# RWKV scan step: block-diagonal layout in persistent PSUM banks, state carry on the tensor engine, and paced issue of the next batch's inversion

A Trainium2 kernel in Tile, reviewed for correctness before it was run.

## The reference

~~~python
import math
import jax, jax.numpy as jnp
from jax import lax
import numpy as np
D_MODEL = 1024
BATCH = 1
SEQ = 1024
DEPTH = 2
HEAD_DIM = 64
N_HEADS_A = 8
N_HEADS_B = 8
N_KV_HEADS_B = 2
DILATED_BRANCHES = ((128, 1), (512, 4), (2048, 16))
WINDOW_B = 128
REL_BUCKETS = 32
REL_MAX_DIST = 1024
N_REL_HEADS = N_HEADS_A + N_HEADS_B
D_ATTN_IN = (3 * N_HEADS_A + N_HEADS_B + 2 * N_KV_HEADS_B) * HEAD_DIM
D_ATTN_OUT = (N_HEADS_A + N_HEADS_B) * HEAD_DIM
RWKV_HEAD = 64
RWKV_HEADS = D_MODEL // RWKV_HEAD
DECAY_LORA = 64
AAA_LORA = 64
GATE_LORA = 128
D_FF = 4 * D_MODEL
N_ATTN_LAYERS = (DEPTH + 1) // 2
N_RWKV_LAYERS = DEPTH // 2
NORM_EPS = 1e-6
GN_EPS = 64e-5
NEG_INF = -1e30
kernel_name = 'hybrid_dilated_swa_rwkv7_encoder'
F32 = jnp.float32
def rms_norm(x, g):
    x32 = x.astype(F32)
    y = x32 * lax.rsqrt(jnp.mean(x32 * x32, axis=-1, keepdims=True) + NORM_EPS)
    return (y * g.astype(F32)).astype(x.dtype)
def t5_bucket(rel):
    nb = REL_BUCKETS // 2
    max_exact = nb // 2
    bucket = jnp.where(rel > 0, nb, 0)
    n = jnp.abs(rel)
    nf = jnp.maximum(n, 1).astype(F32)
    large = max_exact + (jnp.log(nf / max_exact) / math.log(REL_MAX_DIST / max_exact)
                         * (nb - max_exact)).astype(jnp.int32)
    large = jnp.minimum(large, nb - 1)
    return bucket + jnp.where(n < max_exact, n, large)
def band_rel_bias(table_h, block, dilation):
    i = jnp.arange(block)[:, None]
    j = jnp.arange(3 * block)[None, :]
    bucket = t5_bucket((j - block - i) * dilation)
    return jnp.transpose(table_h[bucket], (2, 0, 1))
def banded_attention(q, k, v, bias, radius, block, sink=None):
    nB, H, G, L, hd = q.shape
    nb = -(-L // block)
    pad = nb * block - L
    qb = jnp.pad(q, [(0, 0)] * 3 + [(0, pad), (0, 0)]).reshape(nB, H, G, nb, block, hd)
    def windows(t):
        tb = jnp.pad(t, [(0, 0)] * 3 + [(block, block + pad), (0, 0)]).reshape(nB, H, G, nb + 2, block, hd)
        return jnp.concatenate([tb[:, :, :, :-2], tb[:, :, :, 1:-1], tb[:, :, :, 2:]], axis=-2)
    kb, vb = windows(k), windows(v)
    valid = jnp.pad(jnp.ones((L,), bool), (block, block + pad)).reshape(nb + 2, block)
    valid = jnp.concatenate([valid[:-2], valid[1:-1], valid[2:]], axis=-1)
    rel = jnp.arange(3 * block)[None, :] - block - jnp.arange(block)[:, None]
    mask = (jnp.abs(rel) <= radius)[None] & valid[:, None, :]
    s = jnp.einsum('bhgnqd,bhgnkd->bhgnqk', qb, kb).astype(F32) * (hd ** -0.5)
    s = s + bias.astype(F32)[None, :, None, None]
    s = jnp.where(mask, s, NEG_INF)
    m = jnp.max(s, axis=-1)
    if sink is not None:
        sink_b = sink.astype(F32)[None, :, None, None, None]
        m = jnp.maximum(m, sink_b)
    p = jnp.exp(s - m[..., None])
    denom = jnp.sum(p, axis=-1)
    if sink is not None:
        denom = denom + jnp.exp(sink_b - m)
    o = jnp.einsum('bhgnqk,bhgnkd->bhgnqd', p, vb.astype(F32)) / denom[..., None]
    lse = m + jnp.log(denom)
    o = o.reshape(nB, H, G, nb * block, hd)[..., :L, :]
    lse = lse.reshape(nB, H, G, nb * block)[..., :L]
    return o, lse
def dilated_attention(q, k, v, table_a):
    nB, H, S, hd = q.shape
    outs, lses = [], []
    for window, dil in DILATED_BRANCHES:
        radius = window // 2 // dil
        def split(t):
            return t.reshape(nB, H, S // dil, dil, hd).transpose(0, 1, 3, 2, 4)
        bias = band_rel_bias(table_a, radius, dil)
        o, lse = banded_attention(split(q), split(k), split(v), bias, radius, radius)
        outs.append(o.transpose(0, 1, 3, 2, 4).reshape(nB, H, S, hd))
        lses.append(lse.transpose(0, 1, 3, 2).reshape(nB, H, S))
    wts = jax.nn.softmax(jnp.stack(lses), axis=0)
    return jnp.einsum('rbhs,rbhsd->bhsd', wts, jnp.stack(outs))
def window_gqa(q, k, v, sink, table_b):
    rep = N_HEADS_B // N_KV_HEADS_B
    k = jnp.repeat(k, rep, axis=1)
    v = jnp.repeat(v, rep, axis=1)
    bias = band_rel_bias(table_b, WINDOW_B, 1)
    o, _ = banded_attention(q[:, :, None], k[:, :, None], v[:, :, None], bias, WINDOW_B, WINDOW_B, sink)
    return o[:, :, 0]
def attention_mixer(h, w_in, sink, w_out, rel_table):
    nB, S, _ = h.shape
    proj = h @ w_in
    sizes = [N_HEADS_A * HEAD_DIM] * 3 + [N_HEADS_B * HEAD_DIM, N_KV_HEADS_B * HEAD_DIM, N_KV_HEADS_B * HEAD_DIM]
    cuts = [int(c) for c in np.cumsum(sizes)[:-1]]
    qa, ka, va, qb, kb, vb = jnp.split(proj, cuts, axis=-1)
    def heads(t):
        return t.reshape(nB, S, -1, HEAD_DIM).transpose(0, 2, 1, 3)
    oa = dilated_attention(heads(qa), heads(ka), heads(va), rel_table[:, :N_HEADS_A])
    ob = window_gqa(heads(qb), heads(kb), heads(vb), sink, rel_table[:, N_HEADS_A:])
    o = jnp.concatenate([oa, ob], axis=1).astype(h.dtype)
    o = o.transpose(0, 2, 1, 3).reshape(nB, S, D_ATTN_OUT)
    return o @ w_out
def rwkv7_scan(r, w, k, v, kk, a):
    def step(state, inp):
        r_t, w_t, k_t, v_t, kk_t, a_t = inp
        sa = jnp.einsum('bhvk,bhk->bhv', state, -kk_t)
        state = (state * w_t[:, :, None, :] + sa[..., None] * (kk_t * a_t)[:, :, None, :]
                 + v_t[..., None] * k_t[:, :, None, :])
        return state, jnp.einsum('bhvk,bhk->bhv', state, r_t)
    nB, S, H, N = r.shape
    xs = tuple(jnp.moveaxis(t, 1, 0) for t in (r, w, k, v, kk, a))
    _, out = lax.scan(step, jnp.zeros((nB, H, N, N), F32), xs)
    return jnp.moveaxis(out, 0, 1)
def group_norm(o, gn_w, gn_b):
    mu = jnp.mean(o, axis=-1, keepdims=True)
    var = jnp.mean(jnp.square(o - mu), axis=-1, keepdims=True)
    y = (o - mu) * lax.rsqrt(var + GN_EPS)
    nB, S, H, N = o.shape
    return y.reshape(nB, S, H * N) * gn_w.astype(F32) + gn_b.astype(F32)
def rwkv7_mixer(h, mu_prev, mu_next, w_r, w_k, w_v, w_o, k_k, k_a, r_k, gn_w, gn_b,
                w0, w1, w2, a0, a1, a2, g1, g2):
    nB, S, D = h.shape
    H, N = RWKV_HEADS, RWKV_HEAD
    dx_p = jnp.pad(h, ((0, 0), (1, 0), (0, 0)))[:, :-1] - h
    dx_n = jnp.pad(h, ((0, 0), (0, 1), (0, 0)))[:, 1:] - h
    def mix(c):
        return h + dx_p * mu_prev[c] + dx_n * mu_next[c]
    def heads(t):
        return t.astype(F32).reshape(nB, S, H, N)
    xw, xa, xg = mix(1), mix(4), mix(5)
    r = mix(0) @ w_r
    k = mix(2) @ w_k
    v = mix(3) @ w_v
    kk = heads(k * k_k)
    kk = kk / jnp.maximum(jnp.sqrt(jnp.sum(kk * kk, axis=-1, keepdims=True)), 1e-12)
    rh, vh = heads(r), heads(v)
    dir_out = []
    for d in range(2):
        w_log = -jax.nn.softplus(-(w0[d] + jnp.tanh(xw @ w1[d]) @ w2[d])) - 0.5
        decay = jnp.exp(-jnp.exp(w_log.astype(F32)))
        a = jax.nn.sigmoid(a0[d] + (xa @ a1[d]) @ a2[d])
        g = jax.nn.sigmoid(xg @ g1[d]) @ g2[d]
        kd = heads(k * (1 + (a - 1) * k_a))
        ins = [rh, heads(decay), kd, vh, kk, heads(a)]
        if d == 1:
            ins = [jnp.flip(t, axis=1) for t in ins]
        o = rwkv7_scan(*ins)
        if d == 1:
            o = jnp.flip(o, axis=1)
        bonus = jnp.sum(rh * kd * r_k.astype(F32), axis=-1, keepdims=True) * vh
        dir_out.append((group_norm(o, gn_w, gn_b) + bonus.reshape(nB, S, D)) * g.astype(F32))
    y = dir_out[0] + dir_out[1]
    return y.astype(h.dtype) @ w_o
def setup_inputs(seed: int = 0) -> dict:
    key = jax.random.key(seed)
    ks = iter(jax.random.split(key, 40))
    def nrm(shape, scale):
        return scale * jax.random.normal(next(ks), shape, F32)
    NA, NR, D = N_ATTN_LAYERS, N_RWKV_LAYERS, D_MODEL
    return {
        'x': nrm((BATCH, SEQ, D), 1.0),
        'rel_table': nrm((REL_BUCKETS, N_REL_HEADS), 0.5),
        'norm_g': 1.0 + nrm((DEPTH, 4, D), 0.05),
        'attn_w_in': nrm((NA, D, D_ATTN_IN), D ** -0.5),
        'attn_sink': nrm((NA, N_HEADS_B), 0.5),
        'attn_w_out': nrm((NA, D_ATTN_OUT, D), D_ATTN_OUT ** -0.5),
        'rk_mu_prev': jax.random.uniform(next(ks), (NR, 6, D), F32, 0.0, 0.5),
        'rk_mu_next': jax.random.uniform(next(ks), (NR, 6, D), F32, 0.0, 0.5),
        'rk_w_r': nrm((NR, D, D), D ** -0.5),
        'rk_w_k': nrm((NR, D, D), D ** -0.5),
        'rk_w_v': nrm((NR, D, D), D ** -0.5),
        'rk_w_o': nrm((NR, D, D), D ** -0.5),
        'rk_k_k': 0.85 + nrm((NR, D), 0.05),
        'rk_k_a': 1.0 + nrm((NR, D), 0.05),
        'rk_r_k': nrm((NR, RWKV_HEADS, RWKV_HEAD), 0.1),
        'rk_gn_w': 1.0 + nrm((NR, D), 0.05),
        'rk_gn_b': nrm((NR, D), 0.02),
        'rk_w0': -2.0 + nrm((NR, 2, D), 1.0),
        'rk_w1': nrm((NR, 2, D, DECAY_LORA), D ** -0.5),
        'rk_w2': nrm((NR, 2, DECAY_LORA, D), 0.1 * DECAY_LORA ** -0.5),
        'rk_a0': nrm((NR, 2, D), 0.5),
        'rk_a1': nrm((NR, 2, D, AAA_LORA), D ** -0.5),
        'rk_a2': nrm((NR, 2, AAA_LORA, D), 0.5 * AAA_LORA ** -0.5),
        'rk_g1': nrm((NR, 2, D, GATE_LORA), D ** -0.5),
        'rk_g2': nrm((NR, 2, GATE_LORA, D), GATE_LORA ** -0.5),
        'mlp_w1': nrm((DEPTH, D, D_FF), D ** -0.5),
        'mlp_w2': nrm((DEPTH, D_FF, D), D_FF ** -0.5),
    }
def reference(x, rel_table, norm_g, attn_w_in, attn_sink, attn_w_out,
              rk_mu_prev, rk_mu_next, rk_w_r, rk_w_k, rk_w_v, rk_w_o, rk_k_k, rk_k_a, rk_r_k,
              rk_gn_w, rk_gn_b, rk_w0, rk_w1, rk_w2, rk_a0, rk_a1, rk_a2, rk_g1, rk_g2,
              mlp_w1, mlp_w2):
    h = x
    for layer in range(DEPTH):
        g = norm_g[layer]
        i = layer // 2
        u = rms_norm(h, g[0])
        if layer % 2 == 0:
            u = attention_mixer(u, attn_w_in[i], attn_sink[i], attn_w_out[i], rel_table)
        else:
            u = rwkv7_mixer(u, rk_mu_prev[i], rk_mu_next[i], rk_w_r[i], rk_w_k[i], rk_w_v[i], rk_w_o[i],
                            rk_k_k[i], rk_k_a[i], rk_r_k[i], rk_gn_w[i], rk_gn_b[i],
                            rk_w0[i], rk_w1[i], rk_w2[i], rk_a0[i], rk_a1[i], rk_a2[i], rk_g1[i], rk_g2[i])
        h = h + rms_norm(u, g[1])
        u = rms_norm(h, g[2])
        u = jnp.square(jax.nn.relu(u @ mlp_w1[layer])) @ mlp_w2[layer]
        h = h + rms_norm(u, g[3])
    return h
_drawn_inputs = setup_inputs
def setup_inputs(seed=0):
    import zlib
    import numpy as np
    out = dict(_drawn_inputs(seed))
    spreads = {}
    factors = {'attn_sink': 8.0, 'rk_gn_b': 5.948, 'rk_w1': 5.927, 'rk_w2': 6.125}
    for name, (base, spread) in spreads.items():
        noise = np.random.default_rng([zlib.crc32(name.encode()), seed]).standard_normal(out[name].shape)
        drawn = base * np.exp(spread * noise) if base else spread * noise
        out[name] = __import__('jax').numpy.asarray(drawn.astype(out[name].dtype))
    for name, factor in factors.items():
        out[name] = (out[name] * factor).astype(out[name].dtype)
    return out
~~~

## The kernel before

This version passed the check below.

Parts that the change does not touch are left out, as marked.

~~~python
import numpy as np
from contextlib import ExitStack
import concourse.bass as bass
import concourse.tile as tile
from concourse import mybir
F32 = mybir.dt.float32
F32R = mybir.dt.float32r
AF = mybir.ActivationFunctionType
ALU = mybir.AluOpType
AX = mybir.AxisListType
PSUM = bass.MemoryType.PSUM
DRAM = bass.MemoryType.DRAM
P = 128
T = 1024
D = 1024
FF = 4096
KT = D // P
TT = T // P
EPS = 1e-6
ACT_SET = "natural_log_exp_and_others"
def fsl(i, n):
    return slice(i * n, (i + 1) * n)
class Ctx:
    pass
def setup_consts(tc, ctx, ap):
    nc = tc.nc
    g = Ctx()
    cp = ctx.enter_context(tc.tile_pool(name="consts", bufs=1))
    g.ident = cp.tile([P, P], F32, name="ident")
    nc.sync.dma_start(out=g.ident, in_=ap["c_ident"])
    nc.scalar.preload_act_table_set(ACT_SET)
    g.mhalf = cp.tile([P, 1], F32, name="mhalf")
    nc.vector.memset(g.mhalf, -0.5)
    g.norm_g = ap["norm_g"]
    g.gcol = cp.tile([P, 2, 4, KT], F32, name="gcol")
    nc.sync.dma_start(out=g.gcol, in_=ap["norm_gT"])
    return g
def rstd_of(nc, g, pool, ms, name):
    r = pool.tile(list(ms.shape), F32, tag=name, name=name)
# ... lines 40 to 42 left out
def norm_feed(tc, g, es, grow, put, bank=None):
    nc = tc.nc
    sp = es.enter_context(tc.tile_pool(name="nf", bufs=2, side="right"))
    if bank is None:
        pp = es.enter_context(tc.tile_pool(name="nfp", bufs=2, space=PSUM, side="right"))
        bank = lambda: pp.tile([P, 512], F32, tag="pt", name="pt")
    grow_t = sp.tile([P, D], F32, name="ngrow", bufs=1)
    nc.gpsimd.dma_start(out=grow_t, in_=grow.partition_broadcast(P))
    def feed(tt, h):
        un = sp.tile([P, D], F32, tag="un", name="un")
        ss = sp.tile([P, 1], F32, tag="ss", name="ss")
# ... lines 54 to 62 left out
def split_u(tc, es, es_f, g, grow):
    nc = tc.nc
    pu = es.enter_context(tc.tile_pool(name="u", bufs=1, side="right"))
    uhi = pu.tile([P, KT, T], F32R, name="uhi")
    ulo = pu.tile([P, KT, T], F32R, name="ulo")
# ... lines 68 to 79 left out
class Seven:
    A = {1: (0, "+", 3), 2: (2, "+", 3), 3: (0,), 4: (3,), 5: (0, "+", 1), 6: (2, "-", 0), 7: (1, "-", 3)}
    B = {1: (0, "+", 3), 2: (0,), 3: (1, "-", 3), 4: (2, "-", 0), 5: (3,), 6: (0, "+", 1), 7: (2, "+", 3)}
    TO = {1: ((0, "+"), (3, "+")), 2: ((2, "+"), (3, "-")), 3: ((1, "+"), (3, "+")), 4: ((0, "+"), (2, "+")),
          5: ((0, "-"), (1, "+")), 6: ((3, "+"),), 7: ((0, "+"),)}
    ORDER = (2, 4, 5, 1, 3, 7, 6)
# ... lines 86 to 94 left out
def mlp_u(tc, g, es_t, es_u, es_f, grow):
    nc = tc.nc
    r = Ctx()
    pt = es_t.enter_context(tc.tile_pool(name="m_t2", bufs=1, side="right"))
    pu = es_u.enter_context(tc.tile_pool(name="m_u", bufs=1, side="right"))
    r.t = {2: tuple(pt.tile([P, 4, 512], F32R, name=f"t2{n}") for n in "hl")}
    u = r.u = pu.tile([P, KT, T], F32, name="u")
# ... lines 102 to 109 left out
class MlpPool:
    def __init__(self, tc, es):
        self.p = es.enter_context(tc.tile_pool(name="m_j", bufs=4))
        self.w = es.enter_context(tc.tile_pool(name="m_w", bufs=1))
        self.raw, self.ready = {}, []
    def x(self):
        return self.p.tile([P, 512], F32, tag="x", name="x", bufs=3)
    def parts(self):
        return [self.p.tile([P, 512], F32R, tag=n, name=n) for n in ("hi", "lo")]
    def load(self, nc, w1, p, pool):
        t = self.raw[p] = pool.tile([P, 2, T], F32, tag=f"w{2 + p % 2}", name="w1r", bufs=1)
# ... lines 121 to 126 left out
def mlp(tc, g, es_t, es_u, mu, mj, h_dram, w1, w2, grow, tail):
    nc = tc.nc
    NP = FF // P // 2
    dve, pool = nc.vector, nc.gpsimd
    with ExitStack() as es:
        dp = es.enter_context(tc.tile_pool(name="m_hd", bufs=1, space=DRAM))
        hd = [dp.tile([P, 2, T], F32, name=f"hd{p}") for p in range(NP)]
        pw = es.enter_context(tc.tile_pool(name="m_w3", bufs=1))
        p1 = es.enter_context(tc.tile_pool(name="m_p1", bufs=1))
        ps = [es.enter_context(tc.tile_pool(name=f"m_ps{i}", bufs=n, space=PSUM, side=s))
              for i, (n, s) in enumerate(((6, "left"), (2, "right")))]
        turn = [0]
        def pm():
            turn[0] += 1
            return ps[(turn[0] - 1) % 8 // 6].tile([P, 512], F32, tag="pm", name="pm")
        pools = {"h2": p1, "h3": p1, "w2": mj.w, "w3": pw}
        def raw(kind, i, name):
            return pools[f"{kind}{i}"].tile([P, 2, T], F32, tag=f"{kind}{i}", name=name)
        order = list(range(NP - 4, NP)) + list(range(NP - 4))
        hp, w2s = {}, {}
        HTAG = (2, 3, 0, 1, 4, 5, 2, 3, 0, 1, 4, 5, 0, 2, 3, 2)
# ... lines 148 to 155 left out
        def p2t(tag):
            return pools[tag].tile([P, 2, T], F32, tag=tag, name=tag, bufs=1)
# ... lines 158 to 160 left out
        def make_t(m):
            pl = es_p.enter_context(tc.tile_pool(name=f"m_t{m}", bufs=1))
            hi, lo = mu.t[m] = tuple(pl.tile([P, 4, 512], F32R, name=f"t{m}{n}") for n in "hl")
# ... lines 164 to 168 left out
        def run1(p, m, w):
# ... lines 170 to 175 left out
            if m in (2, 5):
                c[m] = p1.tile([P, 512], F32, tag=f"q{m}", name="q", bufs=2)
# ... lines 178 to 203 left out
        O = Seven.ORDER
# ... lines 205 to 209 left out
        def ahead1():
# ... lines 211 to 215 left out
            if todo and n >= 6 and n % 2 == 0:
                make_t(todo.pop(0))
                if not todo:
                    es_u.close()
                    px = es_t.enter_context(tc.tile_pool(name="m_px", bufs=1, side="right"))
# ... lines 221 to 230 left out
        p2 = es.enter_context(tc.tile_pool(name="m_p2", bufs=4))
# ... lines 232 to 236 left out
        acc = {i: p2.tile([P, 4, 512], F32, name=f"acc{i}", bufs=1) for i in range(4)}
        grow_t = p2.tile([P, D], F32, name="grow", bufs=1)
        nc.gpsimd.dma_start(out=grow_t, in_=grow.partition_broadcast(P))
        def prep2(s, m, c):
# ... lines 241 to 244 left out
            b = mj.parts() if s == 0 and m == 1 else [p2.tile([P, 512], F32R, tag=n, name=n) for n in ("bhi", "blo")]
            factor(nc, Seven.B[m], bb, lambda: p2.tile([P, 512], F32, tag="bx", name="bx", bufs=2), *b, pool, pool)
            return a, b
        steps2 = [(c, m, s) for c in range(len(cuts) - 1) for m in Seven.ORDER2 for s in range(cuts[c], cuts[c + 1])]
        NC = len(cuts) - 1
# ... lines 250 to 279 left out
        NL = NP - cuts[-1]
        fac = []
        for s in range(cuts[-1], NP):
            new = NL > 1 and s < NP - 1
            if new:
                t = [[[[None] * 2 for _ in range(2)] for _ in range(2)] for _ in range(2)]
                for f in range(2):
                    for h in range(2):
                        for k in range(2):
                            x = mj.parts() if k == 0 else [p2.tile([P, 512], F32R, tag=n, name=n) for n in ("bhi", "blo")]
                            for i in range(2):
                                t[k][i][f][h] = x[i]
            else:
                big = [[p2.tile([P, 2, T], F32R, tag=f"{k}{i}", name=f"{k}{i}r", bufs=1) for i in (4, 5)] for k in "hw"]
# ... lines 294 to 313 left out
        def sums(tt):
# ... lines 315 to 321 left out
            ss = [p2.tile([P, 1], F32, tag=f"s{i}", name=f"s{i}", bufs=3) for i in range(2)]
# ... lines 323 to 341 left out
HD = 64
NHA = 8
VROW = 640
BIGNEG = 1e30
WA, WA3, WB = 512, 256, 512
NA = 2 * WA + WA3
def bias_tables(tc, es, ap, bd_a, bd_b):
    nc = tc.nc
    sp = es.enter_context(tc.tile_pool(name="bt", bufs=1))
    pp = es.enter_context(tc.tile_pool(name="btp", bufs=2, space=PSUM))
    dp = es.enter_context(tc.tile_pool(name="btd", bufs=1, space=DRAM))
    row = dp.tile([16, NA + WB], F32, name="bd_r")
    tab = sp.tile([33, 16], F32, name="tab")
# ... lines 355 to 357 left out
    oh = sp.tile([33, n], F32, name="oh")
    nc.sync.dma_start(out=oh, in_=ap["c_onehot"])
    st = sp.tile([16, n], F32, name="st")
    for c0 in range(0, n, 512):
        cn = min(512, n - c0)
        ps = pp.tile([P, 512], F32, tag="ps", name="ps")
# ... lines 364 to 368 left out
    for h in range(8):
        nc.sync.dma_start(out=bd_b[h], in_=row[8 + h:9 + h, NA:].to_broadcast([P, WB]))
def skew(bd, h, off, pitch, rows, cols):
    base = bd[h]
    return bass.AP(base.tensor, base.offset + off + rows - 1, [[pitch - 1, rows], [1, cols]])
def attention(tc, g, ap, ocd):
    nc = tc.nc
    with ExitStack() as es:
        dp = es.enter_context(tc.tile_pool(name="a_d", bufs=1, space=DRAM))
        bd_a = dp.tile([8, P, NA], F32, name="bd_a")
        bd_b = dp.tile([8, P, WB], F32, name="bd_b")
        vd = dp.tile([T, VROW], F32, name="vd")
        o2d = [dp.tile([T, 130], F32, name=f"o2d{i}") for i in range(4)]
        o3d = [dp.tile([T, 130], F32, name=f"o3d{i}") for i in range(4)]
# ... lines 383 to 385 left out
        with ExitStack() as e2:
            pv = e2.enter_context(tc.tile_pool(name="a_v", bufs=1))
            pv2 = e2.enter_context(tc.tile_pool(name="a_v2", bufs=2))
            pp = e2.enter_context(tc.tile_pool(name="a_vp", bufs=4, space=PSUM))
            bias_tables(tc, e2, ap, bd_a, bd_b)
            wr = pv.tile([P, KT, VROW], F32, name="wr")
            whi = pv.tile([P, KT, VROW], F32R, name="whi")
            wlo = pv.tile([P, KT, VROW], F32R, name="wlo")
# ... lines 394 to 396 left out
            for tt in range(TT):
                xt = pv2.tile([P, D], F32, tag="xt", name="xt", bufs=3)
                nc.sync.dma_start(out=xt, in_=ap["x"][fsl(tt, P), :])
                feed(tt, xt)
                vn = pv2.tile([P, VROW], F32, tag="vn", name="vn")
                for c0, cn in ((0, 384), (384, 256)):
                    ps = pp.tile([P, 512], F32, tag="ps", name="ps")
# ... lines 404 to 409 left out
        wp = es.enter_context(tc.tile_pool(name="a_w", bufs=2))
        cp = es.enter_context(tc.tile_pool(name="a_c", bufs=2))
        qp = es.enter_context(tc.tile_pool(name="a_q", bufs=2))
        vp = es.enter_context(tc.tile_pool(name="a_vt", bufs=1))
        bp = es.enter_context(tc.tile_pool(name="a_b", bufs=2))
        sp = es.enter_context(tc.tile_pool(name="a_s", bufs=5))
        mp = es.enter_context(tc.tile_pool(name="a_m", bufs=2))
        op = es.enter_context(tc.tile_pool(name="a_o", bufs=1))
        ps_ = es.enter_context(tc.tile_pool(name="a_ps", bufs=2, space=PSUM))
        def project(widx):
            wr = wp.tile([P, KT, P], F32, tag="wr", name="wr", bufs=1)
            nc.sync.dma_start(out=wr, in_=ap["w_qk"][widx])
            whi = wp.tile([P, KT, P], F32R, tag="whi", name="whi")
            wlo = wp.tile([P, KT, P], F32R, tag="wlo", name="wlo")
            split_w(nc, wr, whi, wlo)
            for half in range(2):
                ps = ps_.tile([P, 512], F32, tag="mm", name="mm")
# ... lines 427 to 430 left out
        def make_q(widx):
            qs = [qp.tile([P, T], F32R, tag=f"q{j}", name=f"q{j}") for j in range(2)]
# ... lines 433 to 440 left out
        def make_k(widx):
            ks = [qp.tile([P, T], F32R, tag=f"k{j}", name=f"k{j}") for j in range(2)]
            kl = [qp.tile([P, T], F32R, tag=f"kl{j}", name=f"kl{j}") for j in range(2)]
# ... lines 444 to 454 left out
        def banded(tiles, q, k, bias, vtile, vcols, mneg, sink=None, W=256):
            po = None
            for i, (qsl, ksl, blocks, boff) in enumerate(tiles):
                nb = len(blocks)
                n = nb * P
                ps = ps_.tile([P, 512], F32, tag="s", name="s", bufs=2)
# ... lines 461 to 463 left out
                s = sp.tile([P, W], F32, tag="S", name="S")
# ... lines 465 to 470 left out
                pt = ps_.tile([P, 512], F32, tag="pt", name="pt")
                st = sp.tile([P, W], F32, tag="ST", name="ST")
# ... lines 473 to 475 left out
                if i % 4 == 0:
                    po = ps_.tile([P, 4, P], F32, tag="o", name="o", bufs=2)
# ... lines 478 to 482 left out
        def normalise(po, j, n, out, dall):
            dcol, o0 = (0, 1) if j == 0 else (64, 0)
            nc.vector.tensor_copy(dall, po[:, :n, dcol])
            rec = mp.tile([P, 4], F32, tag="rec", name="rec")
# ... lines 487 to 496 left out
        for pr in range(4):
            v1 = vp.tile([P, 11, 130], F32, tag="v1", name="v1")
            v2 = vp.tile([P, 8, 130], F32, tag="v2", name="v2")
            v3 = vp.tile([P, 8, 130], F32, tag="v3", name="v3")
# ... lines 501 to 516 left out
            o1, o2, o3 = (op.tile([P, TT, 130], F32, tag=f"o{i}", name=f"o{i}") for i in (1, 2, 3))
            for j in range(2):
# ... lines 519 to 521 left out
                b1 = bp.tile([P, 384], F32, tag="b1", name="b1")
                b2 = bp.tile([P, 384], F32, tag="b2", name="b2")
                nc.sync.dma_start(out=b1, in_=skew(bd_a, h, 0, NA, P, 384))
                nc.sync.dma_start(out=b2, in_=skew(bd_a, h, WA, NA, P, 384))
                b3 = bp.tile([P, P], F32, tag="b3", name="b3")
                nc.sync.dma_start(out=b3, in_=skew(bd_a, h, 2 * WA, NA, P, P))
                for tiles, bias, vt, o in ((t1, b1, v1, o1), (t2, b2, v2, o2), (t3, b3, v3, o3)):
                    mneg = mp.tile([P, 8], F32, tag="mneg", name="mneg")
                    dall = mp.tile([P, 8], F32, tag="dall", name="dall")
# ... lines 531 to 538 left out
            n2 = op.tile([P, TT, 130], F32, tag="n2", name="n2")
            n3 = op.tile([P, TT, 130], F32, tag="n3", name="n3")
# ... lines 541 to 543 left out
            mx = mp.tile([P, TT, 2], F32, tag="mx", name="mx")
            sm = mp.tile([P, TT, 2], F32, tag="sm", name="sm")
            nc.vector.tensor_tensor(out=mx, in0=ls[0], in1=ls[1], op=ALU.max)
            nc.vector.tensor_tensor(out=mx, in0=mx, in1=ls[2], op=ALU.max)
            ws = [mp.tile([P, TT, 2], F32, tag=f"w{i}", name=f"w{i}") for i in range(3)]
# ... lines 549 to 563 left out
            oc = cp.tile([P, TT, P], F32, tag="oc", name="oc")
            nc.vector.tensor_tensor(out=oc, in0=o1[:, :, :128], in1=n2[:, :, :128], op=ALU.add)
            nc.sync.dma_start(out=ocd[pr], in_=oc)
        vb = vp.tile([P, TT, 130], F32, tag="v1", name="vb")
# ... lines 568 to 570 left out
        sk = mp.tile([P, 8], F32, tag="sk", name="sk", bufs=1)
        nsk = mp.tile([P, 8], F32, tag="nsk", name="nsk", bufs=1)
# ... lines 573 to 579 left out
        for pr in range(4):
# ... lines 581 to 583 left out
            oc = cp.tile([P, TT, P], F32, tag="oc", name="oc")
            for j in range(2):
                h = 2 * pr + j
                bb = bp.tile([P, 384], F32, tag="bb", name="bb")
                nc.sync.dma_start(out=bb, in_=skew(bd_b, h, 0, WB, P, 384))
                mneg = mp.tile([P, 8], F32, tag="mneg", name="mneg")
                dall = mp.tile([P, 8], F32, tag="dall", name="dall")
                es_ = mp.tile([P, 8], F32, tag="es", name="es")
# ... lines 592 to 600 left out
def mix_out(tc, g, layer, o_tile, w_dram, h_in, natural, sink):
    nc = tc.nc
    with ExitStack() as es:
        wp = es.enter_context(tc.tile_pool(name="w_o", bufs=1))
        w = [[wp.tile([P, D], F32R, name=f"{n}{kt}") for kt in range(KT)] for n in ("wohi", "wolo")]
        wr_p = es.enter_context(tc.tile_pool(name="w_r", bufs=2))
        t_p = es.enter_context(tc.tile_pool(name="w_t", bufs=2))
        pp = es.enter_context(tc.tile_pool(name="w_p", bufs=2, space=PSUM))
        grow_t = wr_p.tile([P, D], F32, name="grow", bufs=1)
# ... lines 610 to 612 left out
        def begin(tt):
            oc = t_p.tile([P, KT, P], F32, tag="oc", name="oc")
            ins[tt] = *(t_p.tile([P, KT, P], F32R, tag=n, name=n) for n in ("oh", "ol")), oc
            banks[tt] = [pp.tile([P, 512], F32, tag="mm", name="mm", bufs=4 if natural else 6) for _ in range(2)]
# ... lines 617 to 619 left out
        def split(tt, hf):
# ... lines 621 to 623 left out
            if natural:
                src = pp.tile([P, 4, P], F32, tag="t", name="t")
# ... lines 626 to 636 left out
        for kt in range(KT):
            wr = wr_p.tile([P, D], F32, tag="wr", name="wr")
# ... lines 639 to 649 left out
        for tt in range(TT):
# ... lines 651 to 658 left out
            hr = t_p.tile([P, D], F32, tag="hr", name="hr")
            nc.sync.dma_start(out=hr, in_=h_in[:, tt, :])
            sq = wr_p.tile([P, D], F32, tag="wr", name="y")
            ss = [t_p.tile([P, 1], F32, tag=f"s{i}", name=f"s{i}") for i in range(2)]
# ... lines 663 to 677 left out
RC = 64
HC = 8
HT = RC * HC
XP = 2 * (65 + 2 * RC)
KAPPA = 0.6065306597126334
GN_EPS = 64e-5
MIX_ORDER = (0, 1, 2, 4, 3, 5)
def rwkv_u(tc, g, es, ap):
    nc = tc.nc
    pu = es.enter_context(tc.tile_pool(name="r_u", bufs=1, side="right"))
    r = Ctx()
    u = r.u = pu.tile([P, KT, T + 2], F32, name="u")
    nc.gpsimd.memset(u[:, :, 0:1], 0.0)
    nc.gpsimd.memset(u[:, :, T + 1:T + 2], 0.0)
    r.mu = pu.tile([P, 2, 6, KT], F32, name="mu")
    r.c0 = pu.tile([P, 6, KT], F32, name="c0")
# ... lines 694 to 700 left out
def rwkv_proj(tc, g, ap, ru, dr):
    nc = tc.nc
    with ExitStack() as es:
        u, mu, c0 = ru.u, ru.mu, ru.c0
        def pool(name, bufs, side="right", st=es, space=None):
            kw = {"space": space} if space else {"side": side}
            return st.enter_context(tc.tile_pool(name=name, bufs=bufs, reuse_waits="tile", **kw))
# ... lines 708 to 715 left out
        m65 = pl.tile([P, HC * 65], F32, name="m65")
        nc.sync.dma_start(out=m65, in_=ap["c_m65"].partition_broadcast(P))
        par = pc.tile([P, 9, KT], F32, name="par")
        nc.sync.dma_start(out=par, in_=ap["rk_par"])
        KK_, KA_, RK_ = 0, 1, 2
        oka = pc.tile([P, KT], F32, name="oka")
        nc.gpsimd.tensor_scalar(out=oka, in0=par[:, KA_], scalar1=-1.0, scalar2=1.0, op0=ALU.mult, op1=ALU.add)
        blk = pc.tile([P, P], F32, name="blk")
        nc.sync.dma_start(out=blk, in_=ap["c_blkones"])
        tw = [pl.tile([P, T], F32R, name=f"tw{d}") for d in range(2)]
        ta = [pl.tile([P, T], F32R, name=f"ta{d}") for d in range(2)]
        sg = [pc.tile([P, 2, T], F32R, name=f"sg{d}") for d in range(2)]
        def e64(x):
            return x.rearrange("p (e c t) -> p e c t", c=2, t=RC)
        def mix(c, kt, half, p, tag, bufs):
            at = lambda k: u[:, kt, half * 512 + k:half * 512 + 512 + k]
            x = psd.get("x", p0).tile([P, 512], F32, tag="x", name="x")
# ... lines 733 to 736 left out
            xh = p.tile([P, 512], F32R, tag=tag + "h", name=tag + "h", bufs=bufs)
            xl = p.tile([P, 512], F32R, tag=tag + "l", name=tag + "l", bufs=bufs)
# ... lines 739 to 741 left out
        def stream(x_of, w, cols, tags, done):
            n = (cols.stop - cols.start) // P
            banks = [psd.get(t, pp).tile([P, 512], F32, tag=t, name="mm") for t in tags]
            for kt in range(KT):
                xh, xl = x_of(kt)
                wr = pw.tile([P, 512], F32, tag="wr", name="wr")[:, :n * P]
                nc.sync.dma_start(out=wr, in_=w[kt, :, cols])
                whi = pw.tile([P, 512], F32R, tag="wh", name="wh")[:, :n * P]
                wlo = pw.tile([P, 512], F32R, tag="wl", name="wl")[:, :n * P]
# ... lines 751 to 775 left out
        def r_done(half):
            def done(pr, ps):
                o = po.tile([P, 512], F32, tag="o", name="o")
# ... lines 779 to 782 left out
        def k_done(half):
            def done(pr, ps):
                ks[pr, half] = pa.tile([P, 512], F32, tag="k", name="k", bufs=8)
                nc.scalar.activation(ks[pr, half], ps, AF.Copy)
            return done
        def v_done(half):
            def done(pr, ps):
                y = po.tile([P, 512], F32, tag="y", name="y")
                nc.sync.dma_start(out=y, in_=quad(yb, pr, half))
                o = po.tile([P, 512], F32, tag="o", name="o")
# ... lines 793 to 797 left out
        def hidden(c, i, half):
            tgt = (tw, ta)[i]
            hs = fsl(half, 512)
            def done(_, ps):
                th = ph.tile([P, 512], F32, tag="th", name="th")
# ... lines 803 to 808 left out
        def gate_hidden(c, half):
            hs = fsl(half, 512)
            def done(d, ps):
                th = ph.tile([P, 512], F32, tag="th", name="th")
# ... lines 813 to 816 left out
        def l2_weights(src, n, tag):
            raw = pa.tile([P, n, P], F32, tag=tag, name=tag, bufs=1)
# ... lines 819 to 823 left out
            hi = pa.tile([P, n, P], F32R, tag=tag + "h", name=tag + "h")
            lo = pa.tile([P, n, P], F32R, tag=tag + "l", name=tag + "l")
            split_w(nc, raw, hi, lo)
            return hi, lo
        def sm(tag="s0"):
            return psd[tag].tile([P, 512], F32, tag=tag, name="sm")
        class Side:
# ... lines 831 to 846 left out
            def norm(self, nh, pr):
                kk = kks[pr, nh] = pa.tile([P, 512], F32, tag="kk", name="kk", bufs=3)
# ... lines 849 to 852 left out
                rs = pa.tile([P, 4, 2], F32, tag="rs", name="rs")
# ... lines 854 to 865 left out
            def unit(self, w, nh, pr, d):
# ... lines 867 to 871 left out
                if d == 0:
                    w.l = l2_weights(ap["w_l2"][pr], 4, "l2")
                    w.g = l2_weights(ap["w_g2"][pr], 2, "g2")
                    w.r = pa.tile([P, 512], F32, tag="r", name="r")
                    nc.sync.dma_start(out=w.r, in_=quad(dr.rk, pr, nh)[:, 0])
                flat = pa.tile([P, HC * 65], F32, tag="cs", name="cs", bufs=2)
                cs = flat.rearrange("p (e c t) -> p e c t", e=4, c=2)
                xo = pa.tile([P, 4, 2, 2, RC], F32, tag="xo", name="xo", bufs=2)
# ... lines 880 to 899 left out
                o = pa.tile([P, 512], F32, tag="g", name="g", bufs=2)
# ... lines 901 to 903 left out
                kr = pa.tile([P, 512], F32, tag="kr", name="kr", bufs=2)
# ... lines 905 to 909 left out
                if d == 0:
                    w.y = pa.tile([P, 512], F32, tag="y", name="y")
# ... lines 912 to 948 left out
def rwkv_scan(tc, g, ap, dr, yd):
    nc = tc.nc
    NS = T // P
    NX = 4 * (65 + 2 * RC)
    with ExitStack() as es:
        def pool(name, bufs, side="right", space=None):
            kw = {"space": space} if space else {"side": side}
            return es.enter_context(tc.tile_pool(name=name, bufs=bufs, reuse_waits="tile", **kw))
        NQ = 9
# ... lines 958 to 962 left out
        t2 = pool("s_2", 2)
        hp = pool("s_h", 3)
        lp = pool("s_l", 1)
        slots("right", 5, 6, 7)
        cp = pool("s_c", 1, "left")
        t1 = pool("s_1", 1, "left")
        te = pool("s_e", 2, "left")
        ip = pool("s_i", 1, "left")
        slots("left", 0, 1, 2, 8)
        psC = pool("s_pc", 1, space=PSUM)
        psA = pool("s_pa", 2, space=PSUM)
        psB = pool("s_pb", 1, space=PSUM)
        consts = {}
        for n in ("ones64", "center", "amask"):
            consts[n] = cp.tile([P, P], F32, name=n)
            nc.sync.dma_start(out=consts[n], in_=ap["c_" + n])
        par = cp.tile([P, 2, KT], F32, name="par")
        nc.sync.dma_start(out=par, in_=ap["rk_par"][:, 3:5])
        GW_, GB_ = 0, 1
        gneps = cp.tile([P, 1], F32, name="gneps")
        nc.vector.memset(gneps, GN_EPS)
        dp = es.enter_context(tc.tile_pool(name="s_d", bufs=2, space=DRAM))
        hbd = [[t1.tile([P, P], F32, name=f"h{d}{i}") for i in range(2)] for d in range(4)]
        ybd = [t1.tile([P, 2, RC], F32, name=f"y{d}") for d in range(4)]
        for x in sum(hbd, ybd):
            nc.gpsimd.memset(x, 0.0)
        bk = t1.tile([P, 4, 2, 2, RC], F32, name="bk")
        for j in range(2):
            nc.gpsimd.memset(bk[fsl(1 - j, 64), :, j], 0.0)
        def psa():
            return psA.tile([P, 512], F32, tag="A", name="A")
        def psb():
            return psB.tile([P, 512], F32, tag="B", name="B", bufs=1)
        def psl():
            return psB.tile([P, 512], F32, tag="L", name="L", bufs=1)
        def c64(x):
            return x.rearrange("p (c t) -> p c t", t=RC)
        def tokens(d, e, n):
            return slice(e * P, (e + n) * P) if d == 0 else slice((NS - e - n) * P, (NS - e) * P)
        def ordered(x, d):
            return (x if d == 0 else x[:, :, ::-1]).rearrange("p q (c t) -> p q c t", t=RC)
        def quad(x):
            return x.rearrange("p (q c) t -> p q c t", q=2)
        class Batch:
            def __init__(self, b):
# ... lines 1008 to 1010 left out
                self.nd = dp.tile([2, 32, 64, 64], F32, tag="nd", name="nd")
                self.xd = dp.tile([3, 2, 32, 32, 32], F32, tag="xd", name="xd")
        def prep(q, i):
# ... lines 1014 to 1016 left out
            w.af = sp.tile([P, 2, 4, 2, P], F32, tag="af", name="af")
            w.zr, w.bn = ([sp.tile([P, 4, 2, RC], F32, tag=f"{n}{d}", name=f"{n}{d}") for d in range(2)] for n in ("zr", "bn"))
            w.pc = [sp.tile([P, 4], F32, tag=f"pc{d}", name=f"pc{d}") for d in range(2)]
            for d in range(2):
                x = te.tile([P, NX], F32, tag="x", name="x")
                nc.sync.dma_start(out=x, in_=dr.x[d][q.m][:, e, :])
                rk = te.tile([P, 2, 2, P], F32, tag="rk", name="rk")
# ... lines 1024 to 1026 left out
                ipr = te.tile([P, 4, RC], F32, tag="ipr", name="ipr", bufs=1)
# ... lines 1028 to 1040 left out
                for j in range(2):
                    ps = psa()
                    for u in range(4):
                        nc.tensor.matmul(ps[:, fsl(u, P)], lhsT=bk[:, u, j].rearrange("p a b -> p (a b)"),
                                         rhs=zr[:, u].rearrange("p a b -> p (a b)"), start=True, stop=True)
                    o = w.af[:, d, :, j, :]
                    nc.scalar.activation(o, ps.rearrange("p (u t) -> p u t", t=P), AF.Copy)
                    nc.gpsimd.tensor_tensor(out=o, in0=o, in1=consts["amask"].unsqueeze(1).to_broadcast([P, 4, P]),
                                            op=ALU.mult)
                    yield
                for j in range(2):
                    rows = fsl(j, 64)
                    ps = psa()
                    for u in range(4):
                        nc.tensor.transpose(ps[:, fsl(u, RC)], bk[rows, u, j].rearrange("p a b -> p (a b)"),
                                            g.ident[rows, rows])
                    nc.scalar.activation(w.bn[d][:, :, j, :], c64(ps[:, 0:4 * RC]), AF.Copy)
                if d == 1:
                    afv = w.af.rearrange("p d c j t -> p (d c) j t")
                    for j in range(2):
                        nc.sync.dma_start(out=q.nd[j, fsl(i, 8)].transpose([1, 0, 2]),
                                          in_=afv[fsl(1 - j, 64), :, j, 0:64])
                yield
        def invert(q):
            nb = ip.tile([P, 32, 32], F32, tag="nb", name="nb")
            for i in range(2):
                nc.sync.dma_start(out=nb[fsl(i, 64)], in_=q.nd.rearrange("j u s t -> (j u) s t")[:, fsl(i, 32), fsl(i, 32)])
            tmp = ip.tile([P, 512], F32, tag="xtmp", name="xtmp")
            for t in range(30, 0, -1):
# ... lines 1070 to 1074 left out
                if t % 2 == 0:
                    yield
            q.inv = li
            nc.gpsimd.memset(nb.rearrange("p s t -> p (s t)")[:, ::33], 1.0)
            nc.sync.dma_start(out=q.xd[0:2].rearrange("i j u s t -> (i j u) s t"), in_=nb)
            for th in range(2):
                xbt = ip.tile([P, 512], F32, tag="xtmp", name="xbt")[0:64].rearrange("p (t s) -> p t s", s=32)
                nc.scalar.activation(xbt, nb[0:64, :, fsl(th, 16)].transpose([0, 2, 1]), AF.Copy)
                nc.sync.dma_start(out=q.xd[2].rearrange("j u t s -> (j u) t s")[:, fsl(th, 16)], in_=xbt)
            for hf in range(2):
                xt = q.xt[hf] = ip.tile([P, 16, 32], F32, tag="xt", name="xt", bufs=2)
                for j in range(2):
                    for i in (2 * hf, 2 * hf + 1):
                        afv = q.slots[i].af.rearrange("p d c j t -> p (d c) j t")
                        for k in range(2):
                            nc.sync.dma_start(out=afv[fsl(2 - 2 * j + k, 32), :, j, fsl(k, 32)],
                                              in_=q.xd[k, j, fsl(i, 8)].transpose([1, 0, 2]))
                    nc.sync.dma_start(out=xt[fsl(2 - 2 * j, 32)], in_=q.xd[2, j, fsl(hf, 16)].transpose([1, 0, 2]))
                yield
        def post(q, i):
            e = 4 * q.half + i
            w, xt = q.slots[i], q.xt[i // 2]
            w.sv = lp.tile([P, 2, 4, 2, RC], F32, tag="sv", name="sv", bufs=3)
            sv = w.sv.rearrange("p d u j t -> p (d u) j t")
            ps = psb()
            for d in range(2):
                x = te.tile([P, 2, P], F32, tag="v", name="v")
                nc.sync.dma_start(out=x, in_=dr.v[q.m][:, :, tokens(d, e, 1)])
                if d == 1:
                    vr = te.tile([P, 2, P], F32, tag="v", name="vr")
# ... lines 1105 to 1118 left out
            qs = ip.tile([P, 8, 32], F32, tag="qs", name="qs")
# ... lines 1120 to 1124 left out
            for j in range(2):
                r2 = fsl(3 - 2 * j, 32)
                nc.scalar.activation(qs[r2], psv[r2], AF.Copy)
            yield
            ps = psb()
            psv = ps[:, 0:256].rearrange("p (u t) -> p u t", t=32)
            for u in range(8):
                for j in range(2):
                    r1, r2 = fsl(2 - 2 * j, 32), fsl(3 - 2 * j, 32)
                    nc.tensor.matmul(psv[r1, u, :], lhsT=qs[r2, u, :], rhs=af[r2, u, j, 32:64], start=True, stop=True)
            for j in range(2):
                r1 = fsl(2 - 2 * j, 32)
                nc.scalar.activation(af[r1, :, j, 32:64], psv[r1], AF.Copy)
            yield
        def scan(q, i, hs, side):
            w = q.slots[i]
            w.ot = t2.tile([P, 2, 2, 2, RC], F32, tag="ot", name="ot")
            for c in range(2):
                for pr in range(2):
                    for d in range(2):
                        with tc.high_priority(50):
                            ci = 2 * pr + d
                            u = 2 * pr + c
                            zr, bn, af, pc, sv = w.zr[d][:, u], w.bn[d][:, u], w.af[:, d, u], w.pc[d], w.sv[:, d, u]
                            h = hs[ci]
                            ch = psC.tile([P, 512], F32, tag=f"c{ci}", name=f"c{ci}")
                            last = q.half == 1 and i == 3 and c == 1
                            y = ybd[ci]
                            if h is not None and not last:
                                hd = hp.tile([P, P], F32, tag=f"hd{ci}", name=f"hd{ci}", bufs=1)
                                nc.scalar.activation(hd, h, AF.Copy, scale=pc[:, u:u + 1])
                            for j in range(2):
                                nc.tensor.matmul(ch[fsl(1 - j, 64), 0:64], lhsT=af[:, j, 0:64], rhs=sv[:, j, :],
                                                 start=True, stop=h is None)
                            if h is not None:
                                for j in range(2):
                                    nc.tensor.matmul(ch[fsl(1 - j, 64), 0:64], lhsT=zr[:, 0, :], rhs=h[:, fsl(j, 64)],
                                                     start=False, stop=True)
                            nc.scalar.activation(y[0:64, 1], ch[0:64, 0:64], AF.Copy)
                            nc.vector.tensor_copy(y[64:128, 0], ch[64:128, 0:64])
                            for j in range(2):
                                nc.tensor.matmul(ch[fsl(1 - j, 64), 64:128], lhsT=af[:, j, 0:64], rhs=y[:, j], start=True,
                                                 stop=True)
                            nc.vector.tensor_copy(sv[64:128, 0, :], ch[64:128, 64:128])
                            nc.scalar.activation(sv[0:64, 1, :], ch[0:64, 64:128], AF.Copy)
                            if not last:
                                for j in range(2):
                                    nc.tensor.matmul(ch[fsl(j, 64), 128:192], lhsT=bn[:, j, :], rhs=sv[:, j, :], start=True,
                                                     stop=True)
                                hn = hbd[ci][c]
                                for j in range(2):
                                    rows = cols = fsl(j, 64)
                                    if h is None:
                                        nc.vector.tensor_scalar(out=hn[rows, cols], in0=ch[rows, 128:192],
                                                                scalar1=pc[rows, u:u + 1], scalar2=None, op0=ALU.mult)
                                    else:
                                        nc.vector.scalar_tensor_tensor(out=hn[rows, cols], in0=ch[rows, 128:192],
                                                                       scalar=pc[rows, u:u + 1], in1=hd[rows, cols],
                                                                       op0=ALU.mult, op1=ALU.add)
                                hs[ci] = hn
                            for j in range(2):
                                nc.tensor.matmul(ch[fsl(j, 64), 128:192], lhsT=sv[:, j, :], rhs=af[:, j, 64:128],
                                                 start=True, stop=h is None)
                            if h is not None:
                                for j in range(2):
                                    rows = fsl(j, 64)
                                    nc.tensor.matmul(ch[rows, 128:192], lhsT=h[:, rows], rhs=zr[:, 1, :], start=False,
                                                     stop=True)
                            o = w.ot[:, 0, pr, c, :] if d == 0 else w.ot[:, 1, pr, 1 - c, ::-1]
                            nc.scalar.activation(o, ch[:, 128:192], AF.Copy)
                        side()
        def finish(q, i):
# ... lines 1197 to 1200 left out
            gt = t2.tile([P, 2, 2, P], F32, tag="gt", name="gt", bufs=1)
            y = t2.tile([P, 2, 2, P], F32, tag="y", name="y", bufs=1)
# ... lines 1203 to 1206 left out
            sq = t2.tile([P, 2, 2, P], F32, tag="osq", name="osq", bufs=1)
# ... lines 1208 to 1225 left out
        yh = [dp.tile([P, 2, T], F32, name=f"yh{i}", bufs=1) for i in range(2)]
        class Bulk:
# ... lines 1228 to 1237 left out
            def drain(self):
                while self.step():
                    pass
        def first(q):
            while q.xt[0] is None:
                next(q.gi)
# ... lines 1244 to 1246 left out
        for i in range(4):
            b1.add(prep(bs[0], i))
        gi = invert(bs[0])
        b1.drain()
        for x in gi:
            if bs[0].xt[0] is not None:
                break
        b1.add(post(bs[0], 0))
# ... lines 1255 to 1260 left out
        NB = KT
        hs = None
        for G in range(4 * NB):
            b, i = G // 4, G % 4
            q = bs[b]
            if i == 0 and b % 2 == 0:
                hs = [None] * 4
            g2 = G + NQ - 1
            if G == 0:
                q.gi = gi
            if i == 1 and b + 1 < NB:
                bn = bs[b + 1]
                bn.gi = invert(bn)
                while not hasattr(bn, "inv"):
                    next(bn.gi)
            if g2 < 4 * NB:
                if g2 % 4 == 0:
                    bs.append(Batch(g2 // 4))
                b1.add(prep(bs[g2 // 4], g2 % 4))
            if G + 1 < 4 * NB:
                if i == 0:
                    b2.add(post(q, 1), q.gi)
                else:
                    b2.add(post(bs[(G + 1) // 4], (G + 1) % 4))
            if i == 1 and b + 1 < NB:
                b2.add(first(bn))
            n = [0]
            def side():
                n[0] += 1
                b1.step()
                b2.step()
                b3.step()
                if n[0] == 8:
                    b1.drain()
                    b2.drain()
                    b3.drain()
            scan(q, i, hs, side)
            b3.add(finish(q, i))
        b3.drain()
def rwkv(tc, g, ap, es_u, ru, h_in, layer_out):
    with ExitStack() as es:
        dp = es.enter_context(tc.tile_pool(name="r_d", bufs=1, space=DRAM))
        dr = Ctx()
        quad = lambda n, *s: [dp.tile([P, *s], F32, name=f"{n}_{m}") for m in range(KT // 2)]
# ... lines 1305 to 1308 left out
        yd = dp.tile([KT, P, T], F32, name="yd")
        dr.last = []
        rwkv_proj(tc, g, ap, ru, dr)
        es_u.close()
        with ExitStack() as e2:
            for i in dr.last:
                e2.enter_context(tc.issue_after(i.ins))
            pre = tc.nc.scalar.preload_act_table_set(ACT_SET)
# ... lines 1317 to 1319 left out
def host_consts():
# ... lines 1321 to 1345 left out
    return {"c_ident": np.eye(P, dtype=f), "c_onehot": oh, "c_ones64": blk / 64, "c_blkones": blk,
            "c_center": np.eye(P, dtype=f) - blk / 64,
            "c_amask": np.tile(np.concatenate([tri, tri + np.eye(64, dtype=f)], axis=1), (2, 1)),
# ... lines 1349 to 1376 left out
def trunk(tc, ap, out):
    nc = tc.nc
    rows = lambda a: a.rearrange("(t p) d -> p t d", p=P)
    with ExitStack() as es:
        g = setup_consts(tc, es, ap)
        dp = es.enter_context(tc.tile_pool(name="resid", bufs=1, space=DRAM))
        h = [dp.tile([P, TT, D], F32, name=f"h{i}") for i in range(3)]
        ocd = dp.tile([KT, P, TT, P], F32, name="ocd")
        def layer_out(layer, o_tile, w, h_in, hd, natural, tail):
            with ExitStack() as es_m:
                es_t, es_u, es_f = ExitStack(), ExitStack(), ExitStack()
# ... lines 1388 to 1415 left out
def kernel(**inputs):
# ... lines 1417 to 1420 left out
    for name, a in host_layout({k: np.asarray(v) for k, v in inputs.items()}).items():
        arrays[f"in_{name}_dram"] = a = np.ascontiguousarray(a)
        ap[name] = nc.dram_tensor(f"in_{name}_dram", a.shape, mybir.dt.from_np(a.dtype), kind="ExternalInput").ap()
    out = nc.dram_tensor("out_0_dram", (1, T, D), F32, kind="ExternalOutput").ap()
# ... lines 1425 to 1429 left out
~~~

## The change

The change shortens the serial chain of the RWKV scan. Each of the four chains keeps one PSUM bank for the whole scan, zeroed once, so the block-diagonal `y` moves to SBUF in one ScalarE copy. The old state enters the state update through an identity matmul, so one scaled ScalarE copy produces the new state in place of `hd` and two VectorE operations. The next batch's triangular inversion is spread over the `side()` calls, from a first load step to `first(bn)` at call 20, and no longer issued in one burst.

~~~diff
--- before.py
+++ after.py
@@ -982,11 +982,14 @@
         gneps = cp.tile([P, 1], F32, name="gneps")
         nc.vector.memset(gneps, GN_EPS)
         dp = es.enter_context(tc.tile_pool(name="s_d", bufs=2, space=DRAM))
         hbd = [[t1.tile([P, P], F32, name=f"h{d}{i}") for i in range(2)] for d in range(4)]
-        ybd = [t1.tile([P, 2, RC], F32, name=f"y{d}") for d in range(4)]
-        for x in sum(hbd, ybd):
+        yst = [t1.tile([P, 2, RC], F32, name=f"y{d}") for d in range(4)]
+        for x in sum(hbd, []):
             nc.gpsimd.memset(x, 0.0)
+        chs = [psC.tile([P, 512], F32, name=f"c{d}") for d in range(4)]
+        for x in chs:
+            nc.vector.memset(x, 0.0)
         bk = t1.tile([P, 4, 2, 2, RC], F32, name="bk")
         for j in range(2):
             nc.gpsimd.memset(bk[fsl(1 - j, 64), :, j], 0.0)
         def psa():
@@ -1065,8 +1068,9 @@
             nb = ip.tile([P, 32, 32], F32, tag="nb", name="nb")
             for i in range(2):
                 nc.sync.dma_start(out=nb[fsl(i, 64)], in_=q.nd.rearrange("j u s t -> (j u) s t")[:, fsl(i, 32), fsl(i, 32)])
             tmp = ip.tile([P, 512], F32, tag="xtmp", name="xtmp")
+            yield
             for t in range(30, 0, -1):
                 n = 31 - t
                 tv = tmp[:, :t * n].rearrange("p (a b) -> p a b", b=n)
                 nc.vector.tensor_tensor(out=tv, in0=nb[:, 0:t, t:t + 1].to_broadcast([P, t, n]),
@@ -1146,42 +1150,32 @@
                             ci = 2 * pr + d
                             u = 2 * pr + c
                             zr, bn, af, pc, sv = w.zr[d][:, u], w.bn[d][:, u], w.af[:, d, u], w.pc[d], w.sv[:, d, u]
                             h = hs[ci]
-                            ch = psC.tile([P, 512], F32, tag=f"c{ci}", name=f"c{ci}")
+                            ch = chs[ci]
                             last = q.half == 1 and i == 3 and c == 1
-                            y = ybd[ci]
-                            if h is not None and not last:
-                                hd = hp.tile([P, P], F32, tag=f"hd{ci}", name=f"hd{ci}", bufs=1)
-                                nc.scalar.activation(hd, h, AF.Copy, scale=pc[:, u:u + 1])
+                            y = yst[ci]
+                            rs = [fsl(1 - j, 64) for j in range(2)]
                             for j in range(2):
-                                nc.tensor.matmul(ch[fsl(1 - j, 64), 0:64], lhsT=af[:, j, 0:64], rhs=sv[:, j, :],
+                                nc.tensor.matmul(ch[rs[j], fsl(j, 64)], lhsT=af[:, j, 0:64], rhs=sv[:, j, :],
                                                  start=True, stop=h is None)
                             if h is not None:
                                 for j in range(2):
-                                    nc.tensor.matmul(ch[fsl(1 - j, 64), 0:64], lhsT=zr[:, 0, :], rhs=h[:, fsl(j, 64)],
+                                    nc.tensor.matmul(ch[rs[j], fsl(j, 64)], lhsT=zr[:, 0, :], rhs=h[:, fsl(j, 64)],
                                                      start=False, stop=True)
-                            nc.scalar.activation(y[0:64, 1], ch[0:64, 0:64], AF.Copy)
-                            nc.vector.tensor_copy(y[64:128, 0], ch[64:128, 0:64])
+                            nc.scalar.activation(y.rearrange("p j t -> p (j t)"), ch[:, 0:P], AF.Copy)
                             for j in range(2):
-                                nc.tensor.matmul(ch[fsl(1 - j, 64), 64:128], lhsT=af[:, j, 0:64], rhs=y[:, j], start=True,
-                                                 stop=True)
-                            nc.vector.tensor_copy(sv[64:128, 0, :], ch[64:128, 64:128])
-                            nc.scalar.activation(sv[0:64, 1, :], ch[0:64, 64:128], AF.Copy)
+                                nc.tensor.matmul(ch[rs[j], 192:256], lhsT=af[:, j, 0:64], rhs=y[:, j], start=True, stop=True)
+                            nc.vector.tensor_copy(sv[64:128, 0, :], ch[64:128, 192:256])
+                            nc.scalar.activation(sv[0:64, 1, :], ch[0:64, 192:256], AF.Copy)
                             if not last:
+                                if h is not None:
+                                    nc.tensor.matmul(ch[:, 256:384], lhsT=g.ident, rhs=h, start=True, stop=False)
                                 for j in range(2):
-                                    nc.tensor.matmul(ch[fsl(j, 64), 128:192], lhsT=bn[:, j, :], rhs=sv[:, j, :], start=True,
-                                                     stop=True)
+                                    nc.tensor.matmul(ch[fsl(j, 64), 256 + 64 * j:320 + 64 * j], lhsT=bn[:, j, :], rhs=sv[:, j, :],
+                                                     start=h is None, stop=True)
                                 hn = hbd[ci][c]
-                                for j in range(2):
-                                    rows = cols = fsl(j, 64)
-                                    if h is None:
-                                        nc.vector.tensor_scalar(out=hn[rows, cols], in0=ch[rows, 128:192],
-                                                                scalar1=pc[rows, u:u + 1], scalar2=None, op0=ALU.mult)
-                                    else:
-                                        nc.vector.scalar_tensor_tensor(out=hn[rows, cols], in0=ch[rows, 128:192],
-                                                                       scalar=pc[rows, u:u + 1], in1=hd[rows, cols],
-                                                                       op0=ALU.mult, op1=ALU.add)
+                                nc.scalar.activation(hn, ch[:, 256:384], AF.Copy, scale=pc[:, u:u + 1])
                                 hs[ci] = hn
                             for j in range(2):
                                 nc.tensor.matmul(ch[fsl(j, 64), 128:192], lhsT=sv[:, j, :], rhs=af[:, j, 64:128],
                                                  start=True, stop=h is None)
@@ -1267,13 +1261,11 @@
                 hs = [None] * 4
             g2 = G + NQ - 1
             if G == 0:
                 q.gi = gi
-            if i == 1 and b + 1 < NB:
+            if i == 0 and b + 1 < NB:
                 bn = bs[b + 1]
                 bn.gi = invert(bn)
-                while not hasattr(bn, "inv"):
-                    next(bn.gi)
             if g2 < 4 * NB:
                 if g2 % 4 == 0:
                     bs.append(Batch(g2 // 4))
                 b1.add(prep(bs[g2 // 4], g2 % 4))
@@ -1281,16 +1273,20 @@
                 if i == 0:
                     b2.add(post(q, 1), q.gi)
                 else:
                     b2.add(post(bs[(G + 1) // 4], (G + 1) % 4))
-            if i == 1 and b + 1 < NB:
-                b2.add(first(bn))
             n = [0]
             def side():
                 n[0] += 1
                 b1.step()
                 b2.step()
                 b3.step()
+                at = 8 * i + n[0]
+                if b + 1 < NB and (at == 1 or 4 <= at <= 18):
+                    next(bn.gi)
+                if at == 20 and b + 1 < NB:
+                    for _ in first(bn):
+                        pass
                 if n[0] == 8:
                     b1.drain()
                     b2.drain()
                     b3.drain()
~~~

## The check

The check is the build for the chip, then a run in the instruction-level simulator with its race detector on. The run must end, and the outputs must be finite and agree with the reference within bounds. The ways it can end:

A. it passes
B. a data race: two accesses to the same memory (SBUF, PSUM or DRAM) that nothing orders, a PSUM bank conflict among them
C. a semaphore race: a wait that different increments can meet, or an increment or clear that is not ordered with a wait and can change what the wait sees
D. deadlock or hang: instructions wait on each other for ever, whether the build finds the cycle, the simulator stops, or the run times out
E. NaN or inf turns up in an output or on the way
F. wrong values: finite, but they differ from the reference by more than the check allows
G. a read of memory that was never written or still holds another tile's data, or an access out of bounds
H. the build refuses the kernel: no space, an operand or instruction that the hardware rules do not allow, or a check of the builder such as low-precision accumulation
I. the chip stops the program with an error

## The review, before the run

**Zeros in the persistent banks.** `chs` is four full-bank tiles in a bufs=1 pool. With psA (2) and psB (2) that still makes 8 banks. Columns 0:128 receive only `ch[rs[j], fsl(j, 64)]`: rows 64:128 × 0:64 and rows 0:64 × 64:128. No later matmul touches the other two blocks; the other outputs use 128:192, 192:256 and 256:384. `start=True` clears written-bits and not data (the Trainium skill, "PSUM — Partial Sum Buffer"), so the memset zeros survive. The flat copy into `y` therefore gives y[64:128,0] and y[0:64,1] as before, with zeros elsewhere. `yst` needs no memset because all 128 columns are written.

**State block, columns 256:384.** With `h is None`, only the diagonal blocks are written. In the first group the off-diagonal blocks are memset zeros. When `hs` is reset at an even `b`, they hold the last `ident`·`h`, whose off-diagonals are sums of zeros. `hn` is then written whole and stays block diagonal. Scaling (h + bn·sv) by `pc` equals the old `ch*pc + h*pc`. All operands are fp32, so rounding is negligible.

**Accumulation bits.** The two opening groups lie in different quadrants, so both may be open together. `ident`·`h` sets bits on all rows of 256:384, and the two `start=False` matmuls add onto the diagonal blocks. Hoisting the identity's `start=True` between the opening matmul and its `zr` partner would destroy the sum. It is traced after the ScalarE read of the same bank, and same-bank accesses within a tile are serialised, so it cannot move there. The output pair in 128:192 likewise follows the `hn` read.

**Open group.** The off-diagonal parts of the identity's `stop=False` group are never named by a `stop=True` matmul. On the chip `last_mm` has no effect. Counted by quadrant, the two closing matmuls cover all four. A simulator check by exact region could object. This place deserves the least trust.

**Bank sharing and WAR.** The sv copies read disjoint row halves on DVE and ACT, as before. `h` and `hn` alternate through `hbd[ci][c]`. The output matmuls still use the local old `h`.

**Inversion count.** `invert` now yields once before the loop and at t=30,28,…,2, so 16 times before `q.inv`. `side()` calls `next` at at=1 and 4..18, which is 16 calls. `first(bn)` at 20 runs t=1, the diagonal memset, the `xd` traffic and the hf=0 part, which sets `xt[0]`. No StopIteration escapes. `post(bn, 0)` is added at i==3, when at≥25.

**Inputs of the earlier inversion.** Prep runs 8 steps ahead, so batch b+1 is prepared and drained by G=4b−1. For b=0 this depends on the hidden prologue draining batch 1 before G=0. The old code needed that only by G=1. One drain there is likely, since `post(bs[0], 0)` sits in the same queue and scan 0 needs its `sv`. If batch 1 were left queued, the `nd` load at at=1 would precede its writes.

**Slots.** The old `nb` and `xtmp` have their last uses before the old batch's `xt[0]` yield, so bufs=1 is free. The rest of `q.gi` touches only `xd`, `af` and `xt`. For `xt` (bufs=2), `bn.xt[0]` waits on `post(q,1)`, drained at i==0, and `bn.xt[1]` waits on `post(q,3)`, drained at i==2. `nd` and `xd` have their older readers already issued. No cycle appears.

**Small points.** `sum(hbd, [])` flattens correctly. `hp` may now be an empty pool, which should be harmless. A VectorE fp32 memset of PSUM is legal. Copy with a `[P,1]` scale was already in use.

A 0.73, B 0.03, C 0.01, D 0.04, E 0.02, F 0.05, G 0.06, H 0.05, I 0.01

Forecast: A.

## The result

The version passed the check. It also gave the right result on a Trainium2 chip.

## Why

**The zeros that the wide copy needs.** `nc.scalar.activation(y.rearrange("p j t -> p (j t)"), ch[:, 0:P], AF.Copy)` reads four blocks, but the matmuls fill only two, through `ch[rs[j], fsl(j, 64)]`. The other two blocks hold what `nc.vector.memset(x, 0.0)` put into `chs`. No later matmul lands there, because the remaining outputs use columns 128:192, 192:256 and 256:384. A `start=True` matmul clears written-bits over the bank in the quadrants it writes and leaves the data outside its own output alone, so the zeros last for the whole scan. Had `ch` stayed a fresh tile per step, or had a later output used columns 0:128 in the other row half, `y` would have mixed the two heads or read unwritten memory. Neither slip was run.

**The state carry.** The identity matmul writes all of `ch[:, 256:384]` with `start=True, stop=False`. The two `bn`·`sv` matmuls then add on the diagonal blocks with `start=h is None`, which is False there. The single scaled copy gives (h + bn·sv)·pc, equal up to rounding to the removed `hd` path. The off-diagonal blocks stay zero because `h` is block diagonal. When `hs` is reset, those blocks hold zeros from the last identity product, or from the memset in the first group. That matters because `hn` is now written whole.

**Written-bits between groups of one bank.** The identity's `start=True` clears bits in all four quadrants of the bank. Placed between the `af`·`sv` matmul and its `zr` partner with `start=False`, it would have made the partner overwrite the partial sum. In the code it stands after both, and after the copies of `y` and `sv`. Tile keeps accesses to one bank of one tile in traced order. The two opening matmuls may both be open because they lie in different row halves.

**The paced inversion.** `invert` yields once after its loads and at the fifteen even values of `t`, so sixteen times before `q.inv`. The calls in `side()` are one at `at == 1` and fifteen for 4 to 18. At 20, `first(bn)` continues until `xt[0]` is set. `post(bn, 0)` is queued only at `i == 3`, so its first step is at 25 or later. With `first(bn)` moved past 24, `post` could have picked up `None` from `q.xt[0]`; not run.

**Buffers used again.** `nb` and `xtmp` have one slot each. The previous batch finishes with both before its `xt[0]` is set, one batch earlier, so the new loads wait only on work already issued. `bn.xt[0]` takes the slot of `q.xt[0]`, whose last reader `post(q, 1)` is drained at `i == 0`. `bn.xt[1]` is written only in the next batch, after `post(q, 3)` is drained at `i == 2`. Two further `next` calls on `bn.gi` before 20 would have run the second half early; not run.

**Inputs of the early load.** The `nd` load now comes at the batch's first `side()` call. `prep` is queued eight steps ahead and drained within its step, so for `b` of 1 or more batch `b + 1` was finished one step before. For `b = 0` this rests on lines left out before the main loop; batch 1 has its own `nd` tile, so a load ahead of its writes would have read memory that was never written. The pass speaks against that.

The evidence is a single pass and a correct chip run. No run with one of these parts removed is shown, so the arguments above come from the code and do not show which part had least margin.

## On a chip

Here a run on a Trainium2 chip is reported, and it gave the right result. In general a fault in the accumulation bits is silent on the chip: the page "PSUM — Partial Sum Buffer" says that the chip raises no error when one group's clear wipes another's bits, so only a comparison of outputs shows it.

## The review in hindsight

The forecast of A was right. The deciding steps were the map of which rows and columns each matmul writes in the persistent bank, with the point that `start=True` clears bits and not data, and the count of sixteen yields against sixteen calls.

The place it trusted least, the off-diagonal part of the identity's group that no `stop=True` matmul names, drew no objection from the build, the simulator or the chip. The note about batch 1 before step 0 was a fair condition, since the prologue lines are left out; the pass is consistent with its guess of a drain there.

One limit is worth adding. The review counted that the calls do not run past the generator's end, but the tighter bound is the second `xt` half: consuming it early could come before some readers of the slot it takes. The review gave the readers that free that slot, yet did not say how many spare calls remain.

## What to carry to other kernels

When a PSUM tile becomes persistent and some blocks are meant to stay zero, list the row and column range of every write into that bank and confirm that none touches those blocks; a start flag clears written-bits, not data. When several accumulation groups share a bank, check that no start flag falls between the first and the last matmul of another group in the same quadrants. When a generator's work is spread over a loop, count its yields against the calls, and place each consumer and each reader of a reused slot against that count.
